# A change to a kernel

A Trainium2 kernel in raw Bass. Each change is traced through the code before it is run; then its result is given, and at the end why.

## The inputs

From the reference program:

~~~python
D_MODEL = 1024
BATCH = 1
SEQ = 512
DEPTH = 2
N_MIXERS = 2
N_A_LAYERS = (DEPTH + 1) // 2
N_B_LAYERS = DEPTH // 2
RMS_EPS = 1e-6
LRU_WIDTH = D_MODEL
LRU_HEADS = 4
LRU_BLOCK = LRU_WIDTH // LRU_HEADS
CONV_WIDTH = 4
LRU_C = 8.0
RWKV_HEAD = 64
RWKV_HEADS = D_MODEL // RWKV_HEAD
DECAY_LORA = 64
AAA_LORA = 64
GATE_LORA = 128
RWKV_GN_EPS = 64e-5
MEM_LEN = 256
MEM_HEADS = 4
MEM_HEAD_DIM = D_MODEL // MEM_HEADS
D_FF = 4 * D_MODEL
DEPTH_2 = 1
N_MEM = 256
EPS = 1e-6
HEAD_DIM = 64
DIL_PATTERNS = ((128, 1), (512, 4), (2048, 16))
N_GROUPS = len(DIL_PATTERNS)
ATTN_SLOTS = 4
ATTN_HEADS = N_GROUPS * ATTN_SLOTS
ATTN_WIDTH = ATTN_HEADS * HEAD_DIM
ATTN_OUT = ATTN_SLOTS * HEAD_DIM
ROT_DIM = HEAD_DIM // 4
ROPE_THETA = 500000.0
CONV_WIDTH_2 = 768
CONV_K = 3
MEM_HEAD_DIM_2 = 128
MEM_WIDTH = MEM_HEADS * MEM_HEAD_DIM_2
N_BRANCH = 3
IN_COLS = sum(IN_SIZES)
IN_SPLITS = tuple(int(c) for c in np.cumsum(IN_SIZES)[:-1])
N_EXPERT_GROUPS = 4
EXPERTS_PER_GROUP = 8
def setup_inputs(seed=0):
    out = dict(first_inputs(seed))
    for name, value in second_inputs(seed + 1).items():
        if name != "x":
            out[name + "_2"] = value
    return out
def setup_inputs(seed=0):
    import zlib
    import numpy as np
    out = dict(_drawn_inputs(seed))
    spreads = {}
    factors = {'a_gate_b': 7.372,
     'b_w1': 8.0,
     'b_w2': 8.0,
     'b_gn_b': 8.0,
     'g_mem_2': 8.0,
     'g_qn_attn_2': 8.0,
     'g_kn_attn_2': 8.0,
     'g_qn_mem_2': 8.0,
     'g_kn_mem_2': 8.0,
     'b_router_group_2': 33.897,
     'b_router_expert_2': 42.78,
     'g_ffn_2': 5.077}
    for name, (base, spread) in spreads.items():
        noise = np.random.default_rng([zlib.crc32(name.encode()), seed]).standard_normal(out[name].shape)
        drawn = base * np.exp(spread * noise) if base else spread * noise
        out[name] = __import__('jax').numpy.asarray(drawn.astype(out[name].dtype))
    for name, factor in factors.items():
        out[name] = (out[name] * factor).astype(out[name].dtype)
    return out
~~~

## The kernel

This version passes the check below. Parts that the changes do not touch are left out, as marked.

~~~python
from contextlib import ExitStack
import numpy as np
import concourse.bass as bass
from concourse import mybir
F32 = mybir.dt.float32
I32 = mybir.dt.int32
F32R = mybir.dt.float32r
U32 = mybir.dt.uint32
ALU = mybir.AluOpType
ACT = mybir.ActivationFunctionType
AX_X = mybir.AxisListType.X
P = 128
D = 1024
T = 512
DT = D // P
TT = T // P
M = 256
MT = M // P
FF = 4096
EPS = 1e-6
# ... lines 21 to 23 left out
HD = 64
# ... lines 25 to 39 left out
    cols, at = {}, 0
# ... lines 41 to 67 left out
        region, at, n = CCOL[name]
# ... lines 69 to 78 left out
    rot = np.zeros((P, P))
# ... lines 80 to 103 left out
    def __init__(self, name, src, cols, k=D, kind="chan", evac="act", w=None, rows=TT,
                 after=None, split=False):
        self.split = split
        self.name, self.src, self.cols, self.kind, self.evac = name, src, cols, kind, evac
        self.kp = min(k, P)
        self.kt = k // self.kp
# ... lines 110 to 112 left out
        self.after = after
        self.chunks, self.tiles = [], 0
        for c0 in range(0, cols, w):
# ... lines 116 to 123 left out
SHARED = {
# ... lines 125 to 135 left out
    "rwkv_chunk_by_vector": ["u_ready", "state_summed", "state_ready", "wkv_added"],
    "rwkv_chunk_products": ["u_part_done", "state_part_done", "wkv_done"],
# ... lines 138 to 147 stand in the diff
                          "token_done"],
    "routing_by_scalar": ["gained_ready", "row_root_ready", "group_exp_ready", "margin_exp_ready"],
# ... lines 150 to 159 left out
def program(nc, a, out, phases, known):
    ctx = ExitStack()
    with ctx:
        sems, given, marked = {}, {}, {}
        def sem(name):
            name = GROUP.get(name, name)
            if name not in sems:
                sems[name] = ctx.enter_context(nc.semaphore(name))
                given[name] = 0
            return sems[name]
        def mark(name, key, by=1):
            s = sem(name)
            given[GROUP.get(name, name)] += by
            assert (name, key) not in marked, (name, key)
            marked[name, key] = given[GROUP.get(name, name)]
            return s, by
        def at(name, key):
            if known is None:
                return sem(name), 1
            v = known[name, key]
            return at(*v) if isinstance(v, tuple) else (sem(name), v)
        def sb(name, shape, dt=F32):
            return ctx.enter_context(nc.sbuf_tensor(name, shape, dt))
# ... lines 183 to 188 left out
        X = sb("X", [P, DT, T])
        H, HP = both("H", [P, DT, T + 4])
        Wr, WP = both("Wr", [P, 4, SLOT])
        A, AP = both("A", [P, 7 * 8, T], 7)
# ... lines 193 to 199 left out
        SC, SCP = both("SC", [P, 6, T])
        SQ = SC[:, 0:2, :]
        TMP = SC[:, 2:4, :]
        RS = SC[:, 4, :]
# ... lines 204 to 207 left out
        small = sb("small", [P, 256])
# ... lines 209 to 217 left out
        S2 = ctx.enter_context(nc.psum_tensor("score_banks", [P, 2, T], F32))
        B6 = ctx.enter_context(nc.psum_tensor("turn_bank", [P, T], F32))
        B7 = ctx.enter_context(nc.psum_tensor("stat_bank", [P, T], F32))
        flat = Wr.rearrange("p r n -> p (r n)")
        def tile(n, k=None):
            return A[:, n, :] if k is None else A[:, n:n + k, :]
        def pc(name, j=0, n=1):
            first, _ = PCOL[name]
            return par[:, first + j:first + j + n]
        def cc(name, a0=0, n=None):
            r, first, m = CCOL[name]
            return con[r][:, first + a0:first + a0 + (m if n is None else n)]
        EPSC = {EPS: 0, 1e-24: 1, GN_EPS: 2, 1.0: 3, 0.0: 4}
        def eps_col(v):
            return eps_sb[:, EPSC[v]:EPSC[v] + 1]
        def hn(k):
            return H[:, k, 4:]
        def high(n):
            return AP[n // 8][:, n % 8, :]
# ... lines 237 to 242 left out
        ident, ones = cc("ident"), cc("ones")
        plan = []
        def lin(*args, **kw):
            plan.append(Lin(*args, **kw))
        def memory_plan(i, tag, after=None):
# ... lines 248 to 280 left out
            mlp_plan(1, "m1")
        if "C" in phases:
# ... lines 283 to 291 stand in the diff
                lin(n, wi[:, c:c + 768], 768, split=True)
            for b in range(3):
# ... lines 294 to 298 left out
        by_name, tile0, chunk0, tiles, nchunk = {}, {}, {}, [], 0
        for L in plan:
# ... lines 301 to 308 left out
        for tag in ("a0", "a1_"):
            if tag + "q" in by_name:
# ... lines 311 to 316 stand in the diff
                return a.a_gate_w[0, c[0]].rearrange("h (kt p) j -> p (h kt) j", p=P)
            return L.dram(*c)
        def last_use(L, n):
# ... lines 320 to 323 left out
            kg, c0, ww = L.chunks[n]
            t = -(-(c0 + ww) // P) - 1
            return (L.name, t) if kg == L.kt // L.kc - 1 else (L.name, t, kg)
        NU_, SIDE = 4 * TT, 3
        split_uses, split_from, run_of, split0, chunk_uses, run = [], [], [], {}, [], 0
        for L in plan:
            run += bool(L.chunks) and not L.split
            split0[L.name] = len(split_uses)
            for n in range(len(L.chunks)):
# ... lines 333 to 335 left out
                kg, c0, ww = L.chunks[n]
                for j in range(ww // P):
                    t = c0 // P + j
                    split_uses.append((L.name, t) if kg == L.kt // L.kc - 1 else (L.name, t, kg))
                    split_from.append((chunk0[L.name] + n, ww, j))
                    run_of.append(run)
# ... lines 342 to 348 stand in the diff
            slot_before.append(last_in.get(i))
            last_in[i] = s
        for name, free in (("w_o", ("rb_kept", (TT - 1, 7))), ("cx", ("masked", (NU_ - 1, 1)))):
            if name in split0:
                first = next(s for s in range(split0[name], len(split_uses)) if parts_slot[s] == 2)
                region_free[first] = free
        def weight_parts(s):
            if parts_slot[s] == 2:
                v = third_parts.rearrange("p a (k n) -> p a k n", k=8)
            else:
                v = WP[:, 2 + parts_slot[s], :].rearrange("p (a k n) -> p a k n", a=2, k=8)
            return v[:, 0], v[:, 1]
# ... lines 361 to 380 left out
        def first_highs(act, name, n=2):
            weights_high(act, split0[name] + n - 1)
# ... lines 383 to 393 left out
        def high_part(act, key, dst, src, ready, **kw):
            for r in ready:
                act.wait_ge(*at(*r))
            nc.scalar.activation(dst, src, ACT.Copy, **kw).then_inc(*mark("high_part_ready", key))
        def low_part(dve, key, dst, src, hi):
            dve.wait_ge(*at("high_part_ready", key))
            nc.vector.tensor_tensor(dst, src, hi, ALU.subtract).then_inc(
                *mark("low_part_ready", key))
# ... lines 402 to 414 left out
        def bank_for(pe, name, j):
            g = turn_of[name, j]
            if g >= 4:
                who, key = tiles[g - 4]
                pe.wait_ge(*at("products_read_by_" + who, key))
            return banks[g % 4]
# ... lines 421 to 426 left out
        def product(pe, name, rhs, ready, width=T, then=lambda t: None, **kw):
# ... lines 428 to 431 left out
            for n, (kg, c0, ww) in enumerate(L.chunks):
                w = slot_of(pe, name, n, L.kc, ww)
                for j in range(-(-ww // P)):
                    t, m = c0 // P + j, min(P, ww - j * P)
                    bank = bank_for(pe, name, t) if kg == 0 else psum_of(name, t)
                    for k in range(L.kc):
# ... lines 438 to 440 left out
                        mm = pe.matmul(bank[0:m, 0:width], w[:, k, j * P:j * P + m], rhs(kk),
                                       start=(kk == 0), stop=(kk == L.kt - 1))
                    mm.then_inc(
# ... lines 444 to 451 stand in the diff
                    then(t)
# ... lines 453 to 459 stand in the diff
                    pe.wait_ge(*at("weights_split", s))
                    bank = bank_for(pe, L.name, t) if kg == 0 else psum_of(L.name, t)
                    for k in range(L.kc):
# ... lines 463 to 465 left out
                        x_hi, x_lo = rhs(kk)
# ... lines 467 to 470 left out
                    mm.then_inc(*mark("products_done",
                                      (L.name, t) if kg == last_kg else (L.name, t, kg)))
# ... lines 473 to 478 stand in the diff
            banks_, weights = [], [weight_parts(s + t) for t in range(SIDE)]
            for k in range(L.kt):
                x_hi, x_lo = rhs(k)
                for t in range(SIDE):
                    if k == 0:
                        pe.wait_ge(*at("weights_split", s + t))
                        banks_.append(bank_for(pe, L.name, t))
                    pe.wait_ge(*at("high_part_ready", (n, k)))
                    hi, lo = weights[t]
# ... lines 488 to 491 left out
                pe.wait_ge(*at("low_part_ready", (n, k)))
# ... lines 493 to 501 left out
        def take_product(act, name, t, ahead=True):
# ... lines 503 to 513 left out
        def product_rows(pe, name, lhs, ready, then=lambda t: None):
# ... lines 515 to 529 left out
        def norm_squares(act, n, src, ready, tiles_=DT, width=T, dim=D, eps=EPS):
# ... lines 531 to 533 left out
        def norm_square(act, n, t, src, ready, width=T):
# ... lines 535 to 546 left out
        def norm_sum(pe, n, first=0, last=DT - 1, width=T):
# ... lines 548 to 556 left out
            act.wait_ge(*at("squares_summed", (n, tiles_ - 1)))
# ... lines 558 to 561 left out
        def norm_rstd(dve, n, width=T):
            dve.wait_ge(*at("root_ready", n))
            nc.vector.reciprocal(RS[:, 0:width], RS[:, 0:width]).then_inc(*mark("rstd_ready", n))
            dve.wait_ge(*at("rstd_ready", n))
        def norm_apply(dve, n, src, dst, gain, tiles_=DT, width=T):
            norm_rstd(dve, n, width)
            for t in range(tiles_):
                nc.vector.scalar_tensor_tensor(out=dst(t), in0=src(t), scalar=gain(t),
                                               in1=RS[:, 0:width], op0=ALU.mult, op1=ALU.mult).then_inc(
                    *mark("normed_ready", (n, t)))
            marked["norm_applied", n] = ("normed_ready", (n, tiles_ - 1))
# ... lines 573 to 621 left out
        def low_ready(n):
            return lambda k: [("low_part_ready", (n, k))]
# ... lines 624 to 643 left out
        def xt(t):
            return X[:, t, :]
        def arena(first):
            return lambda t: A[:, first + t, :]
        chain = [0]
        def link(dve, ins):
            chain[0] += 1
            ins.then_inc(sem("vector_step"), 1)
            dve.wait_ge(sem("vector_step"), chain[0])
        achain = [0]
        def alink(act, ins):
            achain[0] += 1
            ins.then_inc(sem("scalar_step"), 1)
            act.wait_ge(sem("scalar_step"), achain[0])
# ... lines 658 to 809 left out
        half = A.rearrange("p n (h t) -> p (n h) t", h=2)
        def memory(tag, k):
            return {"a0": H[:, k, 4:4 + M], "a1_": half[:, 64 + k, :], "c": half[:, 88 + k, :]}[tag]
        def key_tile(tag, j):
            return half[:, (108 if tag == "c" else 96) + j, :]
        def value_rows(tag, m, c0, n):
            first = 12 if tag == "c" else 52
            v = A[:, first:first + 4, :].rearrange("p (m a) t -> p m (a t)", m=2)
            return v[:, m, c0:c0 + n]
# ... lines 819 to 866 left out
        def probs(h):
            return A[:, 32 + 2 * (h % 2):34 + 2 * (h % 2), :].rearrange("p a (b m) -> p (a b) m", b=2)
        def turned(h, m):
            return A[:, 36 + 2 * (h % 2) + m, :]
        scores = S2.rearrange("p a (b m) -> p (a b) m", b=2)
# ... lines 872 to 881 left out
        def turned_act(act, tag, h, dt):
            for m in range(MT):
                act.wait_ge(*at("probs_turned", (tag, h, m)))
                if h >= 2 and m == 0:
                    act.wait_ge(*at("products_done", (tag + "ov", (h - 1) * dt - 1)))
                nc.scalar.activation(turned(h, m), (B6 if m == 0 else B7)[:, :], ACT.Copy).then_inc(
                    *mark("turned_ready", (tag, h, m)))
# ... lines 889 to 919 left out
        def scores_pe(pe, tag, h, dt):
            if h:
# ... lines 922 to 932 stand in the diff
        def probs_turn_pe(pe, tag, h):
            pe.wait_ge(*at("probs_normed", (tag, h)))
            pe.wait_ge(*at("products_read_by_act", (tag + "v", by_name[tag + "v"].tiles - 1)))
            for m in range(MT):
                if h:
                    pe.wait_ge(*at("turned_ready", (tag, h - 1, m)))
# ... lines 939 to 941 left out
                mm.then_inc(*mark("probs_turned", (tag, h, m)))
# ... lines 943 to 951 left out
        def softmax_max_dve(dve, tag, h, scale):
            m0 = 32 + 4 * (h % 2)
            dve.wait_ge(*at("scores_ready", (tag, h)))
            link(dve, nc.vector.tensor_reduce(small[:, m0:m0 + 4], scores, AX_X, ALU.max))
            nc.vector.tensor_scalar(small[:, m0:m0 + 4], small[:, m0:m0 + 4], -scale, None,
                                    ALU.mult).then_inc(*mark("row_max_ready", (tag, h)))
# ... lines 958 to 971 left out
        def attend_dve(dve, i, tag):
# ... lines 973 to 991 left out
            norm_add_parts(dve, tag + "x", arena(40),
                           lambda t: ("products_read_by_act", (tag + "o", t)), f"m{i}n", gain(i, 4), 48)
# ... lines 994 to 1049 stand in the diff
            return v.rearrange("p (r i) -> p r i", r=4)
# ... lines 1051 to 1094 stand in the diff
        def score_banks(i):
            return (BK[:, 0:2, :], BK[:, 2:4, :], S2[:, :, :])[i % 3].rearrange("p a t -> p (a t)")
# ... lines 1097 to 1102 left out
        FILLS = ((0, 4), (4, 2))
        def slot_out(i, s):
# ... lines 1105 to 1111 stand in the diff
                pe.wait_ge(*at("products_read_by_act", ("va", 11)))
                pe.wait_ge(*at("probs_ready", ("c", 3, TT - 1)))
# ... lines 1114 to 1168 left out
        def dil_out_dve(dve, i):
# ... lines 1170 to 1172 left out
            nc.vector.tensor_copy(by_class(tile(32 + s // 2)[r, :])[:, n, :], slot_out(i, s)).then_inc(
                *mark("slot_out_read", i))
        def dil_exp_act(act, i):
            c0 = 64 + 8 * (i % 3)
            act.wait_ge(*at("dil_max_ready", i))
            nc.scalar.activation(unit_scores(i), unit_scores(i), ACT.Exp,
                                 bias=small[:, c0 + 4:c0 + 5], scale=0.125,
                                 accum_out=small[:, c0 + 5:c0 + 6]).then_inc(
                *mark("dil_exp_ready", i))
        def dil_turn_act(act, i):
            for f, (k0, nk) in enumerate(FILLS):
                act.wait_ge(*at("dil_turned", (i, f)))
                if i >= 2:
                    act.wait_ge(*at("slot_out", i - 2))
                nc.scalar.activation(unit_turned(i)[:, k0 * P:(k0 + nk) * P],
# ... lines 1188 to 1196 stand in the diff
            if "B" not in phases:
                memory_squares(act, "c")
# ... lines 1199 to 1244 stand in the diff
            for b in range(3):
                for j in range(8):
                    ps = take_product(act, f"gate{b}", j)
                    if b:
                        act.wait_ge(*at("conv2_ready", 5))
# ... lines 1250 to 1254 left out
                high_part(act, ("merged", j), high(j), tile(42 + j), [("merged", j)])
# ... lines 1256 to 1259 left out
        def second_pe(pe):
            if "B" not in phases:
                norm_sum(pe, "cm", width=M)
# ... lines 1263 to 1282 stand in the diff
                if i >= 2:
# ... lines 1284 to 1290 stand in the diff
            for b in range(3):
                product(pe, f"gate{b}", hn_parts2, lambda k: [])
# ... lines 1293 to 1296 left out
            product(pe, "wout2", parts(0, 8), low_ready("merged"),
                    then=lambda t: t and router_pe(pe, t - 1))
# ... lines 1299 to 1313 stand in the diff
                if 1 <= i <= NU:
# ... lines 1315 to 1322 stand in the diff
                    dve.wait_ge(*at("products_read_by_act", (n, j)))
                link(dve, nc.vector.tensor_tensor(u, u, tile(6 + j), ALU.mult))
# ... lines 1325 to 1333 left out
            for b in range(3):
                for j in range(8):
                    dve.wait_ge(*at("products_read_by_act", (f"gate{b}", j)))
# ... lines 1337 to 1340 left out
                    if b:
                        dve.wait_ge(*at("products_read_by_dve", (f"proj{b}", j)))
                        ins = nc.vector.tensor_tensor(tile(42 + j), tile(42 + j), dst, ALU.add)
# ... lines 1344 to 1348 left out
                                low_part(dve, ("merged", j - 1), high(7 + j), tile(41 + j),
                                         high(j - 1))
            low_part(dve, ("merged", 7), high(15), tile(49), high(7))
# ... lines 1352 to 1924 left out
        def take(act, name, dst, func, bias=None, n=8, rows=P):
            for j in range(n):
                ps = take_product(act, name, j)
                kw = {} if bias is None else {"bias": pc(bias, j)}
                nc.scalar.activation(dst(j), ps[0:rows, :], func, **kw).then_inc(
                    *mark("products_read_by_act", (name, j)))
# ... lines 1931 to 1950 left out
            def square(j):
                act.wait_ge(*at("kk_raw", j))
                if j >= 2:
                    act.wait_ge(*at("kk_summed", j - 2))
                nc.scalar.activation(SQ[:, j % 2, :], tile(48 + j), ACT.Square).then_inc(
                    *mark("kk_square", j))
# ... lines 1957 to 2043 left out
        def gmask(part, n=1):
# ... lines 2045 to 2472 left out
                pe.matmul((B6, B7)[j % 2][:, :], cc("blk"), tile(Y0 + j), start=True,
                          stop=True).then_inc(*mark("y_summed", j))
# ... lines 2475 to 2551 left out
        def _(pool):
# ... lines 2553 to 2582 left out
            if "C" in phases:
                if "B" in phases:
                    pool.wait_ge(*at("products_done", ("m1down1", 7)))
                pool.dma_start(shared[:, 0:CWIDTH["C"]], a.conC).then_inc(
                    *mark("loaded_conC", 0, 16))
                if "B" not in phases:
                    pool.dma_start(half[:, 88:96, :], a.mem2T).then_inc(*mark("loaded_c", 0, 16))
                pos = a.positions_2.broadcast_to([P, T])
                pool.dma_start(tile(20).bitcast(I32), pos).then_inc(
# ... lines 2592 to 2596 left out
                pool.dma_start(BR[:, 0:4], a.b_router_group_2.broadcast_to([P, 4])).then_inc(
# ... lines 2598 to 2604 stand in the diff
                pool.wait_ge(*at("products_done", split_uses[third_uses[-1]]))
# ... lines 2606 to 2611 left out
        def _(act):
# ... lines 2613 to 2719 left out
    _, counts = build(None)
    nc, _ = build(counts)
# ... lines 2722 to 2726 left out
~~~

## The check

Each version is built for the chip and then run in the instruction-level simulator with its race detector on. The run must end, and the outputs must be finite and agree with the reference within bounds. A version can fail by a data race, a semaphore race, a deadlock, NaN or inf, wrong values, a read of memory that it has not written, or a refusal by the build. The simulator fills memory that was never written with NaN and refuses most reads of bytes that still belong to an earlier tile.

## Change 1, to the kernel above

~~~diff
--- before.py
+++ after.py
@@ -138,10 +138,11 @@
     "dilated_by_vector": ["masked", "dil_max_ready", "dil_normed", "slot_out_read"],
     "dilated_by_scalar": ["dil_exp_ready", "dil_turned_read"],
     "dilated_products": ["dil_scores_done", "dil_turned", "slot_out"],
-    "heads_by_vector": ["head_normed", "residual_free", "angle_ready", "rotated_read", "roped",
-                        "conv2_ready", "merged"],
-    "heads_by_scalar": ["head_square", "head_root", "half_sine_ready", "sine_ready"],
-    "heads_products": ["head_summed", "rotated"],
+    "heads_by_vector": ["key_normed", "residual_free", "angle_ready", "query_scale_ready",
+                        "head_scale_ready", "rotated_read", "roped", "conv2_ready", "merged"],
+    "heads_by_scalar": ["key_square", "key_root", "head_square", "head_root", "half_sine_ready",
+                        "sine_ready"],
+    "heads_products": ["key_summed", "head_summed", "rotated", "scale_spread"],
     "branches_by_act": ["branch_scaled", "projected"],
     "routing_by_vector": ["row_scale_ready", "group_shifted", "margin_ready", "choices_ready",
                           "extras_known", "rows_known", "first_places_ready", "hidden_ready",
@@ -283,9 +284,9 @@
             wi = a.w_in_2[0]
             lin("ck", a.w_mem_kv_2[0][:, 0:512], 512)
             lin("cv", a.w_mem_kv_2[0][:, 512:1024], 512, kind="row", rows=MT, w=256)
-            lin("cq", wi[:, 4608:5120], 512)
-            lin("qa", wi[:, 0:768], 768)
-            lin("ka", wi[:, 768:1536], 768)
+            lin("cq", wi[:, 4608:5120], 512, split=True)
+            lin("qa", wi[:, 0:768], 768, split=True)
+            lin("ka", wi[:, 768:1536], 768, split=True)
             lin("cov", None, 512, kind="attn", w=512)
             lin("va", wi[:, 1536:2304], 768, kind="row", rows=TT, w=256)
             for n, c in (("cx", 2304), ("cc", 3840), ("cb", 3072)):
@@ -311,6 +312,11 @@
                 q0 = tile0[tag + "q"]
                 late, first = tiles[q0 + 7], tiles[q0 + 8:q0 + 10]
                 tiles[q0 + 7:q0 + 10] = first + [late]
+        if "cov" in by_name:
+            moved = tiles[tile0["cov"]:tile0["cov"] + 4]
+            del tiles[tile0["cov"]:tile0["cov"] + 4]
+            for h in range(4):
+                tiles.insert(tile0["qa"] + 2 * h + 5 + h, moved[h])
         turn_of = {key: g for g, (_, key) in enumerate(tiles)}
         def chunk_source(L, c):
             if L.kind == "gates":
@@ -342,7 +348,7 @@
                 chunk_uses.append(("weights_split", len(split_uses) - 1))
         parts_slot, slot_before, region_free, last_in = [], [], {}, {}
         for s in range(len(split_uses)):
-            two = split_uses[s][0] in ("r", "k_", "v_")
+            two = split_uses[s][0] in ("r", "k_", "v_", "cq", "qa", "ka")
             order_ = [i for i in range(2 if two else 3)]
             i = min(order_, key=lambda i: last_in.get(i, -1))
             parts_slot.append(i)
@@ -444,8 +450,12 @@
                         *mark("products_done", (name, t) if kg == last_kg else (name, t, kg)))
                     if kg == last_kg:
                         then(t)
-        def split_product(pe, L, rhs, ready, then, early=None):
+        def split_product(pe, L, rhs, ready, then, early=None, pair=False):
             s, last_kg = split0[L.name], L.kt // L.kc - 1
+            if pair:
+                two_together(pe, L, rhs, ready)
+                for t in range(2):
+                    then(t)
             if early:
                 side_by_side(pe, L, rhs, *early)
                 for t in range(SIDE):
@@ -453,7 +463,7 @@
             for kg, c0, ww in L.chunks:
                 for j in range(ww // P):
                     t = c0 // P + j
-                    if early and t < SIDE:
+                    if early and t < SIDE or pair and t < 2:
                         s += 1
                         continue
                     hi, lo = weight_parts(s)
@@ -473,6 +483,23 @@
                     if kg == last_kg:
                         then(t)
                     s += 1
+        def two_together(pe, L, rhs, ready):
+            s, banks_ = split0[L.name], []
+            for k in range(L.kt):
+                for r in ready(k):
+                    pe.wait_ge(*at(*r))
+                x_hi, x_lo = rhs(k)
+                for t in range(2):
+                    if k == 0:
+                        pe.wait_ge(*at("weights_split", s + t))
+                        banks_.append(bank_for(pe, L.name, t))
+                    hi, lo = weight_parts(s + t)
+                    pe.matmul(banks_[t][:, :], hi[:, k, :], x_hi, start=(k == 0), stop=False)
+                    pe.matmul(banks_[t][:, :], hi[:, k, :], x_lo, start=False, stop=False)
+                    mm = pe.matmul(banks_[t][:, :], lo[:, k, :], x_hi, start=False,
+                                   stop=(k == L.kt - 1))
+                    if k == L.kt - 1:
+                        mm.then_inc(*mark("products_done", (L.name, t)))
         def side_by_side(pe, L, rhs, n, square):
             s, k_last = split0[L.name], L.kt - 1
             assert L.kt == L.kc
@@ -922,11 +949,11 @@
                 pe.wait_ge(*at("probs_ready", (tag, h - 1, TT - 1)))
             own = tag == "c"
             pe.wait_ge(
-                *at(*(("head_normed", 3) if own else ("products_read_by_act", (tag + "k", 7)))))
+                *at(*(("key_normed", 3) if own else ("products_read_by_act", (tag + "k", 7)))))
             for q in range(TT):
                 for d in range(dt):
                     pe.wait_ge(
-                        *at(*(("head_normed", 4 + h) if own else ("products_read_by_dve", (tag + "q", h * dt + d)))))
+                        *at(*(("products_read_by_act", ("cq", h)) if own else ("products_read_by_dve", (tag + "q", h * dt + d)))))
                     mm = pe.matmul(scores[:, q, :], tile(16 + h * dt + d)[:, q * P:(q + 1) * P],
                                    key_tile(tag, h * dt + d), start=(d == 0), stop=(d == dt - 1))
             mm.then_inc(*mark("scores_ready", (tag, h)))
@@ -994,56 +1021,151 @@
         ROPE_C1, ROPE_C2 = 6.28125, 0.0019350051879882812
         ROPE_C3 = 2 * np.pi - ROPE_C1 - ROPE_C2
         MAGIC = 12582912.0
-        HNORM = [(half[:, 108 + j, :], M, "ones", P, pc("knm")) for j in range(4)] + \
-                [(tile(16 + j), T, "ones", P, pc("qnm")) for j in range(4)] + \
-                [(tile(j), T, "blk", HD, pc("qn")) for j in range(6)] + \
-                [(tile(6 + j), T, "blk", HD, pc("kn")) for j in range(6)]
-        HREADY = [("ck", j) for j in range(4)] + [("cq", j) for j in range(4)] + \
-                 [("qa", j) for j in range(6)] + [("ka", j) for j in range(6)]
-        def hnorm_act(act, lo, hi, between):
-            def square(i):
-                src, w = HNORM[i][0], HNORM[i][1]
-                act.wait_ge(*at("products_read_by_act", HREADY[i]))
-                if i >= lo + 2:
-                    act.wait_ge(*at("head_summed", i - 2))
-                elif lo == 0:
-                    act.wait_ge(*at("squares_summed", ("cn", 7)))
-                nc.scalar.activation(SQ[:, i % 2, 0:w], src, ACT.Square).then_inc(
-                    *mark("head_square", i))
-            square(lo)
-            for i in range(lo, hi):
-                if i + 1 < hi:
-                    square(i + 1)
-                between(i - lo)
-                act.wait_ge(*at("head_summed", i))
-                w = HNORM[i][1]
-                if i >= lo + 2:
-                    act.wait_ge(*at("head_normed", i - 2))
-                elif lo == 0:
-                    act.wait_ge(*at("residual_free", 0))
-                nc.scalar.activation(TMP[:, i % 2, 0:w], (B6, B7)[i % 2][:, 0:w], ACT.Sqrt,
-                                     scale=1.0 / HNORM[i][3], bias=eps_col(EPS)).then_inc(
-                    *mark("head_root", i))
-        def hnorm_pe(pe, lo, first, last):
-            for i in range(lo + first, lo + last + 1):
-                pe.wait_ge(*at("head_square", i))
-                if i >= lo + 2:
-                    pe.wait_ge(*at("head_root", i - 2))
-                elif lo == 0:
-                    pe.wait_ge(*at("root_ready", "cn"))
-                else:
-                    pe.wait_ge(*at("turned_ready", ("c", 3, MT - 1)))
-                w = HNORM[i][1]
-                pe.matmul((B6, B7)[i % 2][:, 0:w], cc(HNORM[i][2]), SQ[:, i % 2, 0:w],
-                          start=True, stop=True).then_inc(*mark("head_summed", i))
-        def hnorm_dve(dve, lo, hi):
-            for i in range(lo, hi):
-                src, w, _, _, g = HNORM[i]
-                dve.wait_ge(*at("head_root", i))
-                s = TMP[:, i % 2, 0:w]
-                link(dve, nc.vector.reciprocal(s, s))
-                nc.vector.scalar_tensor_tensor(out=src, in0=src, scalar=g, in1=s, op0=ALU.mult,
-                                               op1=ALU.mult).then_inc(*mark("head_normed", i))
+        PLAIN = [tile(n) for n in (21, 22, 23, 40, 41, 42, 43, 48)]
+        LOW2 = [high(n) for n in (28, 29, 30, 31, 50, 51, 52, 53)]
+        HSQ = [tile(46), tile(47)]
+        SINE, COSINE = tile(44), tile(45)
+        QSCALE = small[:, 96:112]
+        QSCALE_NEG = small[:, 112:128]
+        def hn_parts2(k):
+            return HP[:, k, 4:], LOW2[k]
+        def head_columns(i):
+            return (4 * i, 1) if i < 4 else (16 + 8 * (i - 4), 2)
+        def key_square_at(j):
+            return SQ[:, j // 2, (j % 2) * M:(j % 2 + 1) * M]
+        def key_squares_act(act):
+            act.wait_ge(*at("squares_summed", ("cn", 7)))
+            for j in range(4):
+                nc.scalar.activation(key_square_at(j), key_tile("c", j), ACT.Square).then_inc(
+                    *mark("key_square", j))
+        def key_sum_pe(pe, j):
+            pe.wait_ge(*at("key_square", j))
+            if j:
+                pe.wait_ge(*at("key_root", j - 1))
+            pe.matmul(B6[:, 0:M], ones, key_square_at(j), start=True, stop=True).then_inc(
+                *mark("key_summed", j))
+        def key_root_act(act, j):
+            act.wait_ge(*at("key_summed", j))
+            if j >= 2:
+                act.wait_ge(*at("key_normed", j - 2))
+            else:
+                act.wait_ge(*at("residual_free", 0))
+            nc.scalar.activation(TMP[:, j % 2, 0:M], B6[:, 0:M], ACT.Sqrt, scale=1.0 / P,
+                                 bias=eps_col(EPS)).then_inc(*mark("key_root", j))
+        def key_norm_dve(dve, j):
+            dve.wait_ge(*at("key_root", j))
+            r = TMP[:, j % 2, 0:M]
+            link(dve, nc.vector.reciprocal(r, r))
+            nc.vector.scalar_tensor_tensor(out=key_tile("c", j), in0=key_tile("c", j),
+                                           scalar=pc("knm"), in1=r, op0=ALU.mult,
+                                           op1=ALU.mult).then_inc(*mark("key_normed", j))
+        def take_head(act, i, name, j, dst, gain_, order_):
+            ps = take_product(act, name, j)
+            if i >= 2:
+                act.wait_ge(*at("head_summed", i - 2))
+            nc.scalar.activation(order_[0](HSQ[i % 2]), order_[1](ps), ACT.Square).then_inc(
+                *mark("head_square", i))
+            nc.scalar.activation(order_[0](dst), order_[1](ps), ACT.Copy, scale=gain_).then_inc(
+                *mark("products_read_by_act", (name, j)))
+        def head_sums_pe(pe, i):
+            pe.wait_ge(*at("head_square", i))
+            if i == 0:
+                pe.wait_ge(*at("root_ready", "cn"))
+            if i in (4, 10):
+                pe.wait_ge(*at("head_root", i // 6))
+            c0, n = head_columns(i)
+            for m in range(TT):
+                mm = pe.matmul(B7[:, c0 + n * m:c0 + n * m + n], HSQ[i % 2][:, m * P:(m + 1) * P],
+                               ones[:, 0:1] if n == 1 else cc("blk")[:, 0:P:HD],
+                               start=True, stop=True)
+            mm.then_inc(*mark("head_summed", i))
+        def head_scale(part):
+            return QSCALE if part == 0 else small[:, 80 + 48 * part:128 + 48 * part]
+        def head_root_act(act, part):
+            act.wait_ge(*at("head_summed", 3 + 6 * part))
+            n = 16 if part == 0 else 48
+            c0 = 0 if part == 0 else 48 * part - 32
+            nc.scalar.activation(head_scale(part), B7[:, c0:c0 + n], ACT.Sqrt,
+                                 scale=1.0 / (P if part == 0 else HD),
+                                 bias=eps_col(EPS)).then_inc(*mark("head_root", part))
+        def head_scale_dve(dve, part):
+            dve.wait_ge(*at("head_root", part))
+            r = head_scale(part)
+            if part:
+                nc.vector.reciprocal(r, r).then_inc(*mark("head_scale_ready", part))
+                return
+            link(dve, nc.vector.reciprocal(r, r))
+            link(dve, nc.vector.tensor_scalar(r, r, P ** -0.5, None, ALU.mult))
+            nc.vector.tensor_scalar(QSCALE_NEG, r, -1.0, None, ALU.mult).then_inc(
+                *mark("query_scale_ready", 0))
+        def query_scale(h, q):
+            return small[:, 96 + 4 * h + q:97 + 4 * h + q]
+        def own_max_dve(dve, h):
+            m0 = 32 + 4 * (h % 2)
+            dve.wait_ge(*at("scores_ready", ("c", h)))
+            link(dve, nc.vector.tensor_reduce(small[:, m0:m0 + 4], scores, AX_X, ALU.max))
+            nc.vector.tensor_tensor(small[:, m0:m0 + 4], small[:, m0:m0 + 4],
+                                    QSCALE_NEG[:, 4 * h:4 * h + 4], ALU.mult).then_inc(
+                *mark("row_max_ready", ("c", h)))
+        def own_exp_act(act, h):
+            act.wait_ge(*at("row_max_ready", ("c", h)))
+            if h >= 2:
+                act.wait_ge(*at("probs_turned", ("c", h - 2, 1)))
+            for q in range(TT):
+                nc.scalar.activation(probs(h)[:, q, :], scores[:, q, :], ACT.Exp,
+                                     bias=small[:, 32 + 4 * (h % 2) + q:33 + 4 * (h % 2) + q],
+                                     scale=query_scale(h, q),
+                                     accum_out=small[:, 40 + 4 * (h % 2) + q:41 + 4 * (h % 2) + q]).then_inc(
+                    *mark("probs_ready", ("c", h, q)))
+        def own_turn_pe(pe, h, m):
+            pe.wait_ge(*at("probs_normed", ("c", h)))
+            if h or m:
+                pe.wait_ge(*at("turned_ready", ("c", h - 1 + m, 1 - m)))
+            for q in range(TT):
+                mm = pe.transpose(B6[:, q * P:(q + 1) * P], probs(h)[:, q, m * P:(m + 1) * P], ident)
+            mm.then_inc(*mark("probs_turned", ("c", h, m)))
+        def own_turned_act(act, h, m):
+            act.wait_ge(*at("probs_turned", ("c", h, m)))
+            if h >= 2 and m == 0:
+                act.wait_ge(*at("products_done", ("cov", h - 2)))
+            nc.scalar.activation(turned(h, m), B6[:, :], ACT.Copy).then_inc(
+                *mark("turned_ready", ("c", h, m)))
+        def own_mix_pe(pe, h):
+            bank = bank_for(pe, "cov", h)
+            for m in range(MT):
+                pe.wait_ge(*at("turned_ready", ("c", h, m)))
+                mm = pe.matmul(bank[:, :], value_rows("c", m, h * P, P), turned(h, m),
+                               start=(m == 0), stop=(m == MT - 1))
+            mm.then_inc(*mark("products_done", ("cov", h)))
+        def own_step_pe(pe, n):
+            if n == 0:
+                head_sums_pe(pe, 2)
+                head_sums_pe(pe, 3)
+            elif n <= 11:
+                head_sums_pe(pe, 3 + n)
+            if n % 2 == 0:
+                if 2 <= n <= 8:
+                    own_turn_pe(pe, n // 2 - 1, 0)
+                if 4 <= n <= 10:
+                    own_mix_pe(pe, n // 2 - 2)
+                if n <= 6:
+                    scores_pe(pe, "c", n // 2, 1)
+            elif 3 <= n <= 9:
+                own_turn_pe(pe, n // 2 - 1, 1)
+        def own_step_act(act, n):
+            if n == 0:
+                head_root_act(act, 0)
+            if n == 7:
+                head_root_act(act, 1)
+            if n % 2 == 0:
+                if n <= 6:
+                    own_exp_act(act, n // 2)
+                if 2 <= n <= 8:
+                    own_turned_act(act, n // 2 - 1, 0)
+                if 4 <= n <= 10:
+                    mixed_act(act, "c", n // 2 - 2, 1)
+            elif 3 <= n <= 9:
+                own_turned_act(act, n // 2 - 1, 1)
         def by_class(v):
             return v.rearrange("p (i r) -> p r i", r=4)
         def class_order(v):
@@ -1051,44 +1173,61 @@
         def angles_dve(dve):
             dve.wait_ge(*at("loaded_conC", 0))
             dve.wait_ge(*at("loaded_positions", 0))
-            dve.wait_ge(*at("head_normed", 7))
-            ang, k = TMP[:, 0, :], TMP[:, 1, :]
-            link(dve, nc.vector.tensor_copy(class_order(ang),
-                                            by_class(tile(20).bitcast(I32))))
+            dve.wait_ge(*at("products_done", ("cv", 3)))
+            ang, k = SINE, COSINE
+            link(dve, nc.vector.tensor_copy(class_order(ang), by_class(tile(20).bitcast(I32))))
             link(dve, nc.vector.tensor_scalar(ang, ang, cc("inv"), None, ALU.mult))
             link(dve, nc.vector.tensor_scalar(k, ang, 1.0 / (2 * np.pi), MAGIC, ALU.mult, ALU.add))
             link(dve, nc.vector.tensor_scalar(k, k, -MAGIC, None, ALU.add))
             for c in (ROPE_C1, ROPE_C2, ROPE_C3):
                 link(dve, nc.vector.scalar_tensor_tensor(out=ang, in0=k, scalar=-c, in1=ang,
                                                          op0=ALU.mult, op1=ALU.add))
-            nc.vector.tensor_scalar(tile(19), ang, 3.1415925, -3.1415925, ALU.min, ALU.max).then_inc(
+            nc.vector.tensor_scalar(ang, ang, 3.1415925, -3.1415925, ALU.min, ALU.max).then_inc(
                 *mark("angle_ready", 0))
+        def cosines_dve(dve):
             dve.wait_ge(*at("half_sine_ready", 0))
-            link(dve, nc.vector.tensor_tensor(tile(18), tile(18), tile(18), ALU.mult))
-            link(dve, nc.vector.tensor_scalar(tile(18), tile(18), -2.0, 1.0, ALU.mult, ALU.add))
+            link(dve, nc.vector.tensor_tensor(COSINE, COSINE, COSINE, ALU.mult))
+            link(dve, nc.vector.tensor_scalar(COSINE, COSINE, -2.0, 1.0, ALU.mult, ALU.add))
         def angles_act(act):
             act.wait_ge(*at("angle_ready", 0))
-            nc.scalar.activation(tile(18), tile(19), ACT.Sin, scale=0.5).then_inc(
+            nc.scalar.activation(COSINE, SINE, ACT.Sin, scale=0.5).then_inc(
                 *mark("half_sine_ready", 0))
-            nc.scalar.activation(tile(19), tile(19), ACT.Sin).then_inc(*mark("sine_ready", 0))
-        def rope_pe(pe):
-            for i in range(12):
-                pe.wait_ge(*at("head_normed", 8 + i))
-                pe.wait_ge(*at("head_root", 19))
-                if i >= 2:
-                    pe.wait_ge(*at("rotated_read", i - 2))
-                pe.matmul((B6, B7)[i % 2][:, :], cc("rot"), tile(i), start=True, stop=True).then_inc(
-                    *mark("rotated", i))
-        def rope_dve(dve):
-            dve.wait_ge(*at("sine_ready", 0))
-            dve.wait_ge(*at("head_normed", 19))
-            for i in range(12):
-                dve.wait_ge(*at("rotated", i))
-                nc.vector.tensor_tensor(TMP[:, i % 2, :], (B6, B7)[i % 2][:, :], tile(19),
-                                        ALU.mult).then_inc(*mark("rotated_read", i))
-                link(dve, nc.vector.tensor_tensor(tile(i), tile(i), tile(18), ALU.mult))
-                nc.vector.tensor_tensor(tile(i), tile(i), TMP[:, i % 2, :], ALU.add).then_inc(
-                    *mark("roped", i))
+            alink(act, nc.scalar.activation(SINE, SINE, ACT.Sin))
+            marked["sine_ready", 0] = ("half_sine_ready", 0)
+        ROPE = (0, 2, 4, 6, 8, 10, 1, 3, 5, 7, 9, 11)
+        def rope_pe(pe, n):
+            i = ROPE[n]
+            name, j = ("qa", i) if i < 6 else ("ka", i - 6)
+            pe.wait_ge(*at("products_read_by_act", (name, j)))
+            if n >= 2:
+                pe.wait_ge(*at("rotated_read", n - 2))
+            elif n == 1:
+                pe.wait_ge(*at("head_root", 2))
+            else:
+                pe.wait_ge(*at("turned_ready", ("c", 3, 1)))
+            pe.matmul((B6, B7)[n % 2][:, :], cc("rot"), tile(i), start=True, stop=True).then_inc(
+                *mark("rotated", n))
+            pe.wait_ge(*at("head_scale_ready", 1 + (i >= 6)))
+            if n >= 2:
+                pe.wait_ge(*at("roped", n - 2))
+            else:
+                pe.wait_ge(*at("probs_ready", ("c", 3, TT - 1)))
+            for m in range(TT):
+                for e in range(2):
+                    c = 128 + 8 * i + 2 * m + e
+                    mm = pe.matmul(S2[HD * e:HD * e + HD, n % 2, m * P:(m + 1) * P],
+                                   small[:, c:c + 1].broadcast_to([P, HD]), ident,
+                                   start=True, stop=True)
+            mm.then_inc(*mark("scale_spread", n))
+        def rope_dve(dve, n):
+            t, w = tile(ROPE[n]), TMP[:, n % 2, :]
+            dve.wait_ge(*at("rotated", n))
+            nc.vector.tensor_tensor(w, (B6, B7)[n % 2][:, :], SINE, ALU.mult).then_inc(
+                *mark("rotated_read", n))
+            link(dve, nc.vector.tensor_tensor(t, t, COSINE, ALU.mult))
+            link(dve, nc.vector.tensor_tensor(t, t, w, ALU.add))
+            dve.wait_ge(*at("scale_spread", n))
+            nc.vector.tensor_tensor(t, t, S2[:, n % 2, :], ALU.mult).then_inc(*mark("roped", n))
         UNITS = [(s, n) for s in range(4) for n in range(TT)]
         VA = A[:, 12:18, :].rearrange("p a t -> p (a t)").rearrange("p (m c) -> p m c", m=TT)
         SCORES = 6 * P
@@ -1105,7 +1244,7 @@
             return score_banks(i)[64 * (s % 2):64 * (s % 2) + 64, SCORES:SCORES + P]
         def dil_scores_pe(pe, i):
             s, n = UNITS[i]
-            pe.wait_ge(*at("roped", 11))
+            pe.wait_ge(*at("roped", 5 if i < 2 else 11))
             if i >= 3:
                 pe.wait_ge(*at("masked", (i - 3, 1)))
             else:
@@ -1188,9 +1327,6 @@
                                      (B6, B7)[f][:, 0:nk * P], ACT.Copy).then_inc(
                     *mark("dil_turned_read", (i, f)))
         NU = len(UNITS)
-        LOW2 = [high(n) for n in (28, 29, 30, 31, 50, 51, 52, 53)]
-        def hn_parts2(k):
-            return HP[:, k, 4:], LOW2[k]
         def gate_tile(b, j):
             return tile((34, 0, 8)[b] + j)
         def second_act(act, prev):
@@ -1199,46 +1335,36 @@
             for j in range(4):
                 take_key(act, "c", j)
             norm_squares(act, "cn", xt, x_ready(prev))
+            key_squares_act(act)
             for j in range(4):
                 take_value(act, "c", j)
-            take(act, "cq", arena(16), ACT.Copy, n=4)
-            def take_qa(j):
-                if j < 6:
-                    ps = take_product(act, "qa", j)
-                    nc.scalar.activation(class_order(tile(j)), by_class(ps), ACT.Copy).then_inc(
-                        *mark("products_read_by_act", ("qa", j)))
-            hnorm_act(act, 0, 8, take_qa)
-            for j in range(6):
-                ps = take_product(act, "ka", j)
-                nc.scalar.activation(class_order(tile(6 + j)), by_class(ps), ACT.Copy).then_inc(
-                    *mark("products_read_by_act", ("ka", j)))
-            for h in range(4):
-                softmax_act(act, "c", h, P ** -0.5)
-                if h:
-                    turned_act(act, "c", h - 1, 1)
-                    mixed_act(act, "c", h - 1, 1)
-            turned_act(act, "c", 3, 1)
-            mixed_act(act, "c", 3, 1)
-            def take_va(j):
+            key_root_act(act, 0)
+            first_highs(act, "cq", 2)
+            for k in range(DT):
+                high_part(act, ("normed", k), HP[:, k, 4:], PLAIN[k], [("normed_ready", ("cn", k))])
+            as_is, turned_ = (lambda v: v, lambda v: v), (class_order, by_class)
+            for j in range(4):
+                take_head(act, j, "cq", j, tile(16 + j), pc("qnm"), as_is)
+                if j:
+                    key_root_act(act, j)
+                if j == 2:
+                    angles_act(act)
+            for n in range(12):
+                take_head(act, 4 + n, "qa" if n < 6 else "ka", n % 6, tile(n),
+                          pc("qn" if n < 6 else "kn"), turned_)
+                own_step_act(act, n)
+            head_root_act(act, 2)
+            for j in range(12):
                 ps = take_product(act, "va", j)
                 nc.scalar.activation(VA[:, j % TT, (j // TT) * 256:(j // TT + 1) * 256],
                                      ps[:, 0:256], ACT.Copy).then_inc(
                     *mark("products_read_by_act", ("va", j)))
-            angles_act(act)
-            hnorm_act(act, 8, 20, take_va)
             first_highs(act, "cx", 2)
             for i in range(NU + 2):
                 if i >= 2:
                     dil_turn_act(act, i - 2)
                 if i < NU:
                     dil_exp_act(act, i)
-                if i < DT:
-                    high_part(act, ("normed", i), SCP[:, i % 2, :], hn(i),
-                              [("normed_in_parts", i - 2)] if i >= 2 else [])
-                if 1 <= i <= DT:
-                    act.wait_ge(*at("low_part_ready", ("normed", i - 1)))
-                    nc.scalar.activation(HP[:, i - 1, 4:], SCP[:, (i - 1) % 2, :], ACT.Copy).then_inc(
-                        *mark("normed_in_parts", i - 1))
             act.wait_ge(*at("slot_out", NU - 1))
             for n, first in (("cx", 0), ("cc", 6), ("cb", 12)):
                 take(act, n, arena(first), ACT.Copy, n=6)
@@ -1263,20 +1389,23 @@
             keys_pe(pe, "c")
             norm_sum(pe, "cn")
             values_pe(pe, "c")
-            product(pe, "cq", hn, lambda k: [("normed_ready", ("cn", k))])
+            def between(t):
+                if t != 1:
+                    key_sum_pe(pe, max(t, 1))
+                if t == 2:
+                    head_sums_pe(pe, 0)
+                    head_sums_pe(pe, 1)
+            key_sum_pe(pe, 0)
+            product(pe, "cq", hn_parts2, low_ready("normed"), then=between, pair=True)
+            product(pe, "qa", hn_parts2, lambda k: [], then=lambda t: own_step_pe(pe, t))
+            product(pe, "ka", hn_parts2, lambda k: [], then=lambda t: own_step_pe(pe, 6 + t))
             pe.wait_ge(*at("loaded_conC", 0))
-            product(pe, "qa", hn, lambda k: [], then=lambda t: hnorm_pe(pe, 0, t, t))
-            hnorm_pe(pe, 0, 6, 7)
-            product(pe, "ka", hn, lambda k: [])
-            for h in range(5):
-                if h < 4:
-                    scores_pe(pe, "c", h, 1)
-                if h:
-                    probs_turn_pe(pe, "c", h - 1)
-                    mix_pe(pe, "c", h - 1, 1)
-            product_rows(pe, "va", lambda k, m: by_class(hn(k))[:, m, :], lambda k: [],
-                         then=lambda t: hnorm_pe(pe, 8, t, t))
-            rope_pe(pe)
+            def with_rope(t):
+                if t == 0:
+                    head_sums_pe(pe, 15)
+                rope_pe(pe, t)
+            product_rows(pe, "va", lambda k, m: by_class(PLAIN[k])[:, m, :], lambda k: [],
+                         then=with_rope)
             for i in range(NU + 2):
                 if i < NU:
                     dil_scores_pe(pe, i)
@@ -1284,7 +1413,7 @@
                     dil_mix_pe(pe, i - 2)
             pe.wait_ge(*at("slot_out_read", NU - 1))
             for n in ("cx", "cc", "cb"):
-                product(pe, n, hn_parts2, lambda k: [("normed_in_parts", k)])
+                product(pe, n, hn_parts2, lambda k: [])
             branch = (arena(32), arena(18), arena(24))
             ready = (lambda k: [("slot_out_read", NU - 1)], lambda k: [("conv2_ready", k)],
                      lambda k: [("products_read_by_act", ("cov", k))])
@@ -1299,15 +1428,30 @@
         def second_dve(dve):
             if "B" not in phases:
                 memory_norm(dve, "c")
-            norm_apply(dve, "cn", xt, hn, lambda t: pc("g_mix", t))
             nc.vector.memset(small[:, 254:255], 0.0).then_inc(*mark("residual_free", 0))
-            hnorm_dve(dve, 0, 8)
+            norm_rstd(dve, "cn")
+            for k in range(DT + 1):
+                if k < DT:
+                    nc.vector.scalar_tensor_tensor(
+                        out=PLAIN[k], in0=xt(k), scalar=pc("g_mix", k), in1=RS[:, :], op0=ALU.mult,
+                        op1=ALU.mult).then_inc(*mark("normed_ready", ("cn", k)))
+                if k:
+                    low_part(dve, ("normed", k - 1), LOW2[k - 1], PLAIN[k - 1], HP[:, k - 1, 4:])
+            marked["norm_applied", "cn"] = ("normed_ready", ("cn", DT - 1))
+            for j in range(2):
+                key_norm_dve(dve, j)
+            angles_dve(dve)
+            for j in range(2, 4):
+                key_norm_dve(dve, j)
+            cosines_dve(dve)
+            head_scale_dve(dve, 0)
             for h in range(4):
-                softmax_max_dve(dve, "c", h, P ** -0.5)
+                own_max_dve(dve, h)
                 softmax_norm_dve(dve, "c", h)
-            angles_dve(dve)
-            hnorm_dve(dve, 8, 20)
-            rope_dve(dve)
+            head_scale_dve(dve, 1)
+            head_scale_dve(dve, 2)
+            for n in range(12):
+                rope_dve(dve, n)
             for i in range(NU + 3):
                 if i >= 3:
                     dil_out_dve(dve, i - 3)
@@ -1315,8 +1459,6 @@
                     dil_norm_dve(dve, i - 1)
                 if i < NU:
                     dil_mask_dve(dve, i)
-                if i < DT:
-                    low_part(dve, ("normed", i), LOW2[i], hn(i), SCP[:, i % 2, :])
             for j in range(6):
                 u, y = tile(j), tile(18 + j)
                 for n in ("cx", "cc", "cb"):
@@ -2598,7 +2740,7 @@
                     *mark("loaded_router_bias", 0, 16))
                 pool.dma_start(BR[:, 4:36], a.b_router_expert_2.broadcast_to([P, 32])).then_inc(
                     *mark("loaded_router_bias2", 0, 16))
-                for n in ("cx", "cc", "cb", "gate0", "gate1", "gate2", "wout2"):
+                for n in ("cq", "qa", "ka", "cx", "cc", "cb", "gate0", "gate1", "gate2", "wout2"):
                     split_weights(pool, n)
             if "D" in phases:
                 third_uses = [s for s in range(len(split_uses)) if parts_slot[s] == 2]
~~~

### Trace

1. Inventory in diff order.
- SHARED: regroups heads semaphores for vector, scalar and tensor engines.
- Plan: `cq`, `qa`, `ka` become `split=True`; the four `cov` turns move inside the `qa`/`ka` turns; the three names use two part slots.
- `split_product`: gains `pair`; `two_together` takes two banks at once.
- `scores_pe`: waits change to `key_normed` 3 and `products_read_by_act` of `cq`.
- The hnorm block goes. New: key norms in B6/SQ/TMP; head sums in B7, HSQ tiles 46 and 47, `small` 96:224; own attention steps.
- Angles and rope: SINE/COSINE in tiles 44 and 45, rope scale spread through S2.
- `dil_scores_pe`: waits `roped` 5 or 11.
- `second_act`, `second_pe`, `second_dve`: new order; PLAIN, LOW2 and HP are filled up front.
- Pool also splits the three weights.

2. Turn order. The bank turns must match PE order, or `bank_for` waits on the wrong read. Inserts fall at qa+5, +8, +11, +14. The list is qa0..qa4, cov0, qa5, ka0, cov1, ka1, ka2, cov2, ka3, ka4, cov3, ka5. PE calls `own_mix_pe` at n=4, 6, 8, 10, after qa4, ka0, ka2, ka4. All four agree. `ka1` is four turns after `cov0`, which ACT reads at its n=4. `turn_of` is built after the move.

3. The pair. `two_together` waits for low parts k=0..7, `weights_split` s and s+1, and a bank each. ACT issues `first_highs(act, "cq", 2)` before the eight `high_part` calls, so both weights are available. The later loop skips t<2 while advancing s. `low_part_ready` implies the high part, since `low_part` waits on it. Each bank starts once and stops at k=7. The ring rules for Wr slots 2 and 3 and `take_product`'s look-ahead are left out; `run` increases at `va`, which separates `cx` from `ka`.

4. Key path. Does key squaring read a key not yet written? `key_squares_act` drops the wait on `("ck", j)`, but waits `squares_summed ("cn", 7)`, a round trip fed by ACT squares issued after the key writes, and ACT is strict FIFO. SQ is free by the same wait. Halves: j=0..3 fill SQ[0] 0:256, 256:512, then SQ[1]. PE key sums: 0 before `cq`; 1 at t=0; none at t=1; 2 at t=2; 3 at t=3. Each waits the preceding `key_root`, which protects the single B6 bank. Root 2 waits `key_normed` 0, root 3 waits 1, so TMP is safe. DVE norms 0 and 1 come before the angles; ACT waits for the angles only after root 2. No cycle.

5. `residual_free` now precedes the norm wait. Could TMP still be in use? ACT reaches `key_root_act(0)` after `norm_squares` with `x_ready(prev)`, so the residual writes to X have already been waited for.

6. Head sums. B7 columns: i=0..3 give 0:16, i=4..9 give 16:64, i=10..15 give 64:112. Roots read 0:16, 16:64, 64:112 into `small` 96:112, 128:176, 176:224. Rope's last column is 128+88+6+1=223. PE waits for root 0 before sum 4 and root 1 before sum 10. ACT emits root 0 at n=0 (sum 3 is PE step 0) and root 1 at n=7 (sum 9 is PE step 6); PE meets i=10 at step 7, after releasing ka1. HSQ: take i waits sum i-2; i=4 needs sum 2 from step 0, i=15 needs 13 from step 10. Sum 15 comes at va t=0, where ACT's root 2 needs it. Closed without a cycle.

7. The PE wait on `loaded_conC` has moved behind `ka`; sum 4 reads `cc("blk")`, which lies in `con["all"]`. Is that read ordered? PE waits `loaded_conall` first; `loaded_conC` is ordered too, since `head_square` 4 follows `angles_act` on ACT, which waits `angle_ready` from DVE, which waits `loaded_conC`. That second order is transitive.

8. Own attention, h=0: scores at PE step 0 (keys 3, cq0), max on DVE after `head_scale_dve(0)`, exp at ACT n=0. Turn m=0 at PE step 2, evacuated ACT n=2; m=1 at step 3, evacuated n=3; mix at step 4. h=2: scores step 4 wait exp 1 (ACT n=2); `turned(2,0)` waits cov0 from step 4. h=3: turns at steps 8 and 9, mix at 10. B6 for each turn waits the previous evacuation. The first turn has no B6 wait, but `probs_normed` needs scores, which need `key_normed` 3 and so root 3.
Exp with scale r/sqrt(128) and bias -max times that scale is consistent because r is positive. QSCALE_NEG is written without `link`, then read after the linked `tensor_reduce`. The wait in that `link` is on the increment of the `tensor_reduce`, a later DVE instruction than the write, so it covers the write too, and that passes.

9. Buffers. PLAIN 21-23, 40-43, 48; LOW2 28-31, 50-53; probs 32-35; turned 36-39; values 12-15; queries 16-19; positions 20; keys 54-55; sine, cosine and squares 44-47. They are disjoint. Tiles 44-47 held the `c` memory: angles wait `products_done ("cv", 3)`, and HSQ follows `cq` products, later in PE order. VA 12:18 is written only after `va` products, which follow mix 3 and the scores. Gates still read HP and LOW2. `va` reads PLAIN, written before the low parts PE waited for.

10. Rope. PE n=0 waits `turned_ready (c,3,1)` for B6 and n=1 `head_root` 2 for B7; later trips wait `rotated_read` n-2. S2[:, n%2] is one bank, waiting exp 3, then `roped` n-2. The spread matmul has a broadcast fp32 column as stationary [128,64] and ident moving, so output[r, j] = small[j, c]; rows start at 0 and 64, legal column tiles. DVE reads one PSUM input per instruction. The middle trip n=6 takes tile 1, n=11 tile 11. SINE has no direct wait, but `alink` finishes it before ACT emits any `qa` read mark, which `rotated` needs. Gain goes in before rotation, and the per-token scale commutes with it.
Class order is used on both square and copy, so columns match.

11. `dil_scores_pe`: units 0 and 1 are slot 0. If heads run group by group, as in `tile(32 + s // 2)` style, they need tiles 0,2,4,6,8,10, exactly roped 0..5. Unit 2, the first to use S2, waits roped 11. B6/B7 reuse follows `dil_normed`, after the ropes on DVE; the turn's lines are left out.

12. Pool. Splits of `cq` now stand behind the bias loads, whose neighbouring waits are partly left out; nothing printed shows a wait on later work. Semaphore groups each keep one engine.

13. Weighing. No printed line yields a fault. The riskiest new access is PE's early read of `blk` together with SINE, the first closed by `pe.wait_ge(*at("loaded_conall", 0))`, the second by `dve.wait_ge(*at("loaded_conC", 0))` through `angle_ready` and `alink`. What risk remains is in the unseen weight ring and pool waits. The forecast is a pass.

Verdict before the run: it passes the check (chance of passing: 75 in 100).

### Result

The version deadlocked.

~~~text
DeadlockException: Deadlock detected!
simulate(): machine quiescent with 30 timeline(s) still parked — deadlock:
  core 0 I-1124: parked on SemWait { wait: SyncWait { sync_type: semaphore, id: 135, ant_name: Some("weights_high"), wait_mode: sem_ge_imm, wait_value: Some(233), wait_reg: None }, receive_overhead_ns: 35 }
  core 0 I-18104: parked on SemWait { wait: SyncWait { sync_type: semaphore, id: 194, ant_name: Some("dilated_by_vector"), wait_mode: sem_ge_imm, wait_value: Some(4), wait_reg: None }, receive_overhead_ns: 12 }
  core 0 I-25212: parked on SemWait { wait: SyncWait { sync_type: semaphore, id: 195, ant_name: Some("dilated_by_scalar"), wait_mode: sem_ge_imm, wait_value: Some(1), wait_reg: None }, receive_overhead_ns: 7 }
[cut]
~~~

## Trying a fix

PE (I-18104) waits `dilated_by_vector` 4, likely `dil_normed` 0 after three mask marks. DVE (I-25212) waits `dilated_by_scalar` 1, which is `dil_exp_ready` 0 from ACT. `weights_high` 233 is likely Pool's wait for a `cx` high. ACT's own line is cut. PE has passed `va`, so ACT is likely inside `first_highs(act, "cx", 2)`, ahead of `dil_exp_act(act, 0)`. The change confined `cq`, `qa` and `ka` to part slots 0 and 1, so slot 2 is the least recently used when `cx` starts. Thus `("cx", 0)` takes slot 2, and `region_free` ties it to `masked` (15, 1), which needs the exps behind it. A repair must give the two highs made before the loop slots 0 and 1. Choosing their slots keeps the early preparation and the guard on the third region.

~~~diff
--- before.py
+++ after.py
@@ -349,5 +349,6 @@
         parts_slot, slot_before, region_free, last_in = [], [], {}, {}
         for s in range(len(split_uses)):
-            two = split_uses[s][0] in ("r", "k_", "v_", "cq", "qa", "ka")
+            two = (split_uses[s][0] in ("r", "k_", "v_", "cq", "qa", "ka")
+                   or split_uses[s] in (("cx", 0), ("cx", 1)))
             order_ = [i for i in range(2 if two else 3)]
             i = min(order_, key=lambda i: last_in.get(i, -1))
~~~

`("cx", 0)` and `("cx", 1)` reuse the slots of the last two `ka` products, finished before ACT takes `va`. `("cx", 2)` then takes slot 2, and `region_free` moves to it, so its wait falls after the dilated loop. No memory is added. The rotation of later split weights shifts, and the left-out look-ahead and chunk ring could still object. Code after the loop has not yet run and may hide a second fault. A pass is more likely than not. Chance of passing: 72 in 100.

The patched version passed the check.

The run bears out that the first two `cx` parts must stay off slot 2 until the dilated loop has run; the printed message lines name no engine, and the remaining lines are cut. The try inferred the engines, and also, without the left-out lines, where the `("cx", 2)` wait falls. The line that waits on `region_free` is left out too; that ACT meets it in `first_highs` is inferred from the printed order, the messages and the passing patch. The try's "A repair must give the two highs made before the loop slots 0 and 1" was too strict: making those highs after the dilated loop would also take ACT's wait out of the cycle, but would give up their early preparation. The patch cures the cycle and gives up no part of the change and no printed early preparation. The patched version was not run on a chip.

## Why change 1 failed

The deciding rule is that the third weight-parts slot is lent out until the last dilated unit is masked: `for name, free in (... ("cx", ("masked", (NU_ - 1, 1))))` binds the first slot-2 use from `cx` on. The kernel before the change had no split uses of `cq`, `qa` or `ka`; its passing shows that its rotation kept the early `cx` parts clear of that wait. By the code's own waits, a chip would hang too (not run).

The trace in hindsight. Step 3 was right that the two early weights of `cq` are available and that `run` separates `cx` from `ka`, but it never asked the same of the two early weights of `cx` and never ran the slot choice, although the kernel prints `i = min(order_, key=lambda i: last_in.get(i, -1))`.

Step 12 then said "nothing printed shows a wait on later work". That may hold for the splits of `cq`, of which it spoke, but not for those of `cx` in the same list: `region_free[first] = free` ties a `cx` slot to `masked` (15, 1). Step 13's "No printed line yields a fault" is therefore false.

Carrying `last_in` through the 4 + 6 + 6 = 16 two-slot uses, and setting the result beside the unchanged `first_highs(act, "cx", 2)`, would have pointed to the cycle. Step 1 listed the two-slot line, but no step followed what it does to later uses. Step 13 named the `blk` read as riskiest, and put the weight ring down as unseen although the choice rule and the `region_free` assignment were printed.

To carry over. When a change adds or restricts uses in a least-recently-used slot choice, run the choice on to the next unrestricted uses, and check whether a slot with a late release now falls to a use that an engine needs before the work producing that release.
